# A change to a kernel

A Trainium2 kernel in raw Bass. Each change is traced through the code before it is run; then its result is given, and at the end why.

## The inputs

From the reference program:

~~~python
D_MODEL = 2048
BATCH = 1
SEQ = 256
DEPTH = 1
CHUNK = 64
EPS = 1e-6
ATTN_WIDTH = D_MODEL // 2
HEAD_DIM = 64
N_Q_HEADS = ATTN_WIDTH // HEAD_DIM
N_KV_HEADS = max(1, N_Q_HEADS // 8)
Q_PER_KV = N_Q_HEADS // N_KV_HEADS
WINDOW = 128
WINDOW_CHUNKS = max(1, WINDOW // CHUNK)
KEY_BLOCK = WINDOW_CHUNKS * CHUNK
RET_WIDTH = D_MODEL - ATTN_WIDTH
RET_HEAD_DIM = 256
N_RET_HEADS = RET_WIDTH // RET_HEAD_DIM
D_FF = 4 * D_MODEL
KV_WIDTH = N_KV_HEADS * HEAD_DIM
IN_COLS = ATTN_WIDTH + 2 * KV_WIDTH + 4 * RET_WIDTH
N_MOD = 6
kernel_name = "hybrid_swa_sink_retention_block"
_drawn_inputs = setup_inputs
def setup_inputs(seed: int = 0) -> dict:
    key = jax.random.key(seed)
    ks = jax.random.split(key, 16)
    f32 = jnp.float32
    nrm = lambda k, shape, s: jax.random.normal(k, shape, f32) * s
    return {
        "x": nrm(ks[0], (BATCH, SEQ, D_MODEL), 1.0),
        "c": nrm(ks[1], (BATCH, D_MODEL), 1.0),
        "w_ada": nrm(ks[2], (DEPTH, D_MODEL, N_MOD * D_MODEL), 0.5 * D_MODEL ** -0.5),
        "b_ada": nrm(ks[3], (DEPTH, N_MOD * D_MODEL), 0.01),
        "g_mix": 1.0 + nrm(ks[4], (DEPTH, D_MODEL), 0.02),
        "w_in": nrm(ks[5], (DEPTH, D_MODEL, IN_COLS), D_MODEL ** -0.5),
        "beta_attn": 1.0 + nrm(ks[6], (DEPTH, ATTN_WIDTH), 0.02),
        "sinks": nrm(ks[7], (DEPTH, N_Q_HEADS), 1.0),
        "g_ret": 1.0 + nrm(ks[8], (DEPTH, RET_WIDTH), 0.02),
        "w_out": nrm(ks[9], (DEPTH, D_MODEL, D_MODEL), D_MODEL ** -0.5),
        "g_ffn": 1.0 + nrm(ks[10], (DEPTH, D_MODEL), 0.02),
        "w1": nrm(ks[11], (DEPTH, D_MODEL, D_FF), D_MODEL ** -0.5),
        "w2": nrm(ks[12], (DEPTH, D_FF, D_MODEL), D_FF ** -0.5),
        "g_final": 1.0 + nrm(ks[13], (D_MODEL,), 0.02),
    }
def setup_inputs(seed=0):
    import zlib
    import numpy as np
    out = dict(_drawn_inputs(seed))
    spreads = {}
    factors = {'b_ada': 2.878,
     'g_mix': 5.408,
     'beta_attn': 25.723,
     'sinks': 8.0,
     'g_ret': 38.336,
     'g_ffn': 18.901,
     'g_final': 7.88}
    for name, (base, spread) in spreads.items():
        noise = np.random.default_rng([zlib.crc32(name.encode()), seed]).standard_normal(out[name].shape)
        drawn = base * np.exp(spread * noise) if base else spread * noise
        out[name] = __import__('jax').numpy.asarray(drawn.astype(out[name].dtype))
    for name, factor in factors.items():
        out[name] = (out[name] * factor).astype(out[name].dtype)
    return out
~~~

## The kernel

This version passes the check below. Parts that the changes do not touch are left out, as marked.

~~~python
from contextlib import ExitStack
import numpy as np
import concourse.bass as bass
from concourse import mybir
F32 = mybir.dt.float32
F32R = mybir.dt.float32r
ACT = mybir.ActivationFunctionType
ALU = mybir.AluOpType
AX_X = mybir.AxisListType.X
P = 128
D = 2048
T = 256
TT = T // P
KT = D // P
CHUNK = 64
HEAD = 64
# ... lines 17 to 25 left out
STAGES = 4
FEAT_COLS = 256
TOK_COLS = 512
STRIPS = D // TOK_COLS
# ... lines 30 to 35 left out
JOBS = [("feat", KV0)]
# ... lines 37 to 42 left out
J_Q, J_QKR, J_VR, J_GR, J_OA, J_OR, J_MLP = 1, 5, 13, 15, 17, 21, 25
N_GROUPS = [4 if kind == "tok" else 2 for kind, _ in JOBS]
FIRST = [sum(N_GROUPS[:j]) for j in range(len(JOBS) + 1)]
SUPER = FF // D
G_MLP = FIRST[J_MLP]
F_JOBS = D // FEAT_COLS
B_GROUPS = 2 * F_JOBS
T_GROUPS = 4
SH1, SC1, GT1, SH2, SC2, GT2 = (n * D for n in range(6))
# ... lines 52 to 57 stand in the diff
def build(nc, x, c, w_ada, b_ada, g_mix, w_in, beta_attn, sinks, g_ret, w_out, g_ffn, w1, w2,
          g_final, consts, decay_in, out):
    with ExitStack() as ctx:
# ... lines 61 to 66 left out
        def sb(name, shape, dt, offset):
            return nc.alloc_sbuf_tensor_at(name, shape, dt, offset=offset)
        def sem(name):
            return ctx.enter_context(nc.semaphore(name))
        x_sb = sb("x_sb", [P, TT, D], F32, region(16))
        act_hl = sb("act_hl", [P, KT, 2 * T], F32R, region(32))
        y_at = region(32)
        xn_T = sb("xn_T", [P, KT, T], F32, y_at)
        xn = sb("xn", [P, TT, D], F32, y_at + 16384)
# ... lines 76 to 82 stand in the diff
        w_lo = sb("w_lo", [P, 2, G], F32R, region(16))
        acc = sb("acc", [P, 2, D], F32, region(16))
        ada = sb("ada", [P, 2, D], F32, region(16))
# ... lines 86 to 89 left out
        f_acc = sb("f_acc", [P, TT, D], F32, r_at)
# ... lines 91 to 96 left out
        tmp = sb("tmp", [P, 2, T], F32, region(2))
# ... lines 98 to 101 left out
        small = sb("small", [P, 352], F32, region(1.375))
        assert place["at"] <= 229368
        vec_T = small[:, 0:64]
        scale1, shift1, scale2, shift2 = (small[:, 64 + 16 * n:80 + 16 * n] for n in range(4))
# ... lines 106 to 109 left out
        rstd = small[:, 216:218]
        mean_sq = small[:, 218:220]
# ... lines 112 to 116 left out
        p_inv = small[:, 240:244]
        bn6 = small[:, 244:292]
        bn2 = small[:, 292:308]
        gn_rstd = small[:, 308:316]
# ... lines 121 to 126 stand in the diff
        decay_loaded, gfin_loaded, out_stored = map(sem, ("decay_loaded", "gfin_loaded", "out_stored"))
        bias_loaded = [sem(f"bias_loaded{n}") for n in range(2)]
        stage_full = [sem(f"stage_full{n}") for n in range(STAGES)]
        ada_full = [sem(f"ada_full{n}") for n in range(2)]
        hi_ready = sem("hi_ready")
        lo_ready = sem("lo_ready")
# ... lines 133 to 143 stand in the diff
            sem, ("probs_turned", "probs_T_ready", "pv_done", "att_hi", "att_ready"))
# ... lines 145 to 154 stand in the diff
        w1_v = w1[0].rearrange("(k p) n -> p k n", p=P)
        w2_v = w2[0].rearrange("(k p) n -> p k n", p=P)
        x_v = x[0].rearrange("(t p) n -> p t n", p=P)
        out_v = out[0].rearrange("(t p) n -> p t n", p=P)
# ... lines 159 to 166 left out
        def ada_before(g):
            return min(48, g - g // 7)
        block = ctx.enter_context(nc.Block())
        @block.sync
        def _(sp):
            for n in range(PRE):
                col, k = FIRST_UNITS[n % 2][0], n // 2
# ... lines 174 to 185 stand in the diff
            for j in range(J_MLP):
# ... lines 187 to 204 stand in the diff
            def w2_block(s, g0):
                with sp.Fori(0, STRIPS) as n:
                    for q in range(T_GROUPS):
# ... lines 208 to 227 stand in the diff
            def start_sum(col, a):
                nonlocal zeroed
                nc.gpsimd.memset(acc[:, a, :], 0.0).then_inc(acc_zeroed, 1)
                zeroed += 1
                pool.wait_ge(acc_zeroed, zeroed)
                pool.dma_start(acc[0:1, a, :], b_ada[0:1, col:col + D]).then_inc(bias_loaded[a], 16)
                biased[a] += 1
# ... lines 235 to 242 stand in the diff
                start_sum(col, a)
                pool.wait_ge(bias_loaded[a], 16 * biased[a])
# ... lines 245 to 260 stand in the diff
            act.dma_start(vec_rows[V_FFN:V_FFN + KT, :], g_ffn.rearrange("a (k p) -> (a k) p", p=P)).then_inc(vec_loaded, 16)
            act.dma_start(vec_rows[V_BETA:V_BETA + 8, :], beta_attn.rearrange("a (k p) -> (a k) p", p=P)).then_inc(vec_loaded, 16)
            act.dma_start(vec_rows[V_GRET:V_GRET + 8, :], g_ret.rearrange("a (k p) -> (a k) p", p=P)).then_inc(vec_loaded, 16)
            act.dma_start(vec_rows[V_C:V_C + KT, :], c.rearrange("a (k p) -> (a k) p", p=P)).then_inc(vec_loaded, 16)
            act.dma_start(cst[:, :], consts).then_inc(cst_loaded, 16)
            act.dma_start(x_sb[:, :, :], x_v).then_inc(x_loaded, 16)
            act.dma_start(sink_row, sinks.to_broadcast([P, 16])).then_inc(sinks_loaded, 16)
            act.wait_ge(x_loaded, 16)
            for t in range(TT):
                nc.scalar.activation(act_hl[:, 4 * t:4 * t + 4, :], x_sb[:, t, :].rearrange("p (k n) -> p k n", k=4), ACT.Square,
                                     accum_out=sq_sum[:, t:t + 1]).then_inc(squares, 1)
            def root(dst, src, n):
                act.wait_ge(var_ready, n)
                nc.scalar.activation(dst, src, ACT.Sqrt).then_inc(std_ready, 1)
            root(std, mean_sq, 1)
            for r in range(8):
# ... lines 277 to 288 stand in the diff
                    act.wait_ge(group_used, g - 1)
# ... lines 290 to 295 stand in the diff
                for t in range(TT):
                    act.wait_ge(squares, squared[0])
                    nc.scalar.activation(junk, x_sb[:, t, n * 512:(n + 1) * 512], ACT.Square,
                                         accum_out=sq_sum[:, 4 * t + n:4 * t + n + 1]).then_inc(squares, 1)
                    squared[0] += 1
            def copy_cross(used, pair):
                act.wait_ge(group_used, used)
# ... lines 303 to 315 left out
            def copy_probs_T(b):
# ... lines 317 to 319 left out
                nc.scalar.activation(probs_T[:, 256:768], ps[:, 2, :], ACT.Copy).then_inc(probs_T_ready, 1)
                nc.scalar.activation(probs_T[:, 0:256], ps[:, 3, 0:256], ACT.Copy).then_inc(probs_T_ready, 1)
            def attention_head(b):
                act.wait_ge(pv_done, b + 1)
                if b == 0:
                    act.wait_ge(act_ready, KT)
                nc.scalar.activation(attn_hl[:, b, 0:T], ps[:, 3, 256:512], ACT.Copy, scale=vec_T[:, V_BETA + b:V_BETA + b + 1]).then_inc(att_hi, 1)
            def retention_head(h):
                act.wait_ge(ret_turned, h + 1)
                if h == 0:
                    act.wait_ge(group_used, FIRST[J_OA])
                for e in range(2):
                    k = 2 * h + e
                    nc.scalar.activation(act_hl[:, PAIRS + k, 0:T], ps[:, h, e * T:(e + 1) * T], ACT.Copy,
# ... lines 334 to 340 stand in the diff
                        b = j - J_QKR - 2
                        if 0 <= b < PAIRS:
# ... lines 343 to 349 left out
                        if j == 1:
                            act.wait_ge(kv_spread, 1)
                            nc.scalar.activation(k_dup[:, :, :], ps[:, 0, :].rearrange("p (k n) -> p k n", k=2), ACT.Copy,
                                                 scale=float(HEAD) ** -0.5).then_inc(scaled_keys, 1)
# ... lines 354 to 356 left out
                        if JOBS[j - 1][0] == "tok" and J_GR <= j - 1 < J_OA:
                            n = j - 1 - J_GR
                            act.wait_ge(group_used, FIRST[j])
                            pair = (j - 1) % 2
                            if n == 0:
                                act.wait_ge(scores_done, PAIRS)
                            nc.scalar.activation(gate[:, :, n * 512:(n + 1) * 512], ps_job[:, 2 * pair:2 * pair + 2, :], ACT.Exp,
                                                 scale=-1.0).then_inc(gate_exp, 1)
# ... lines 365 to 373 left out
                        retention_head(1)
                    if j == J_OA + 3 and q == 0:
# ... lines 376 to 400 stand in the diff
            def hidden_head(n, k0):
                act.wait_ge(hid_f32, n + 1)
                nc.scalar.activation(hid_hl[:, bass.ds(k0, 2), 0:T], tmp[:, :, :], ACT.Copy).then_inc(hid_hi, 1)
            PB = J_MLP % 2
# ... lines 405 to 414 left out
            def w1_rest(n0, g0, fill0, with_ada=False):
                with act.Fori(0, F_JOBS // 2 - 1) as m:
                    for u in range(4):
                        jj, q = u // 2, u % 2
# ... lines 419 to 427 left out
            def w2_block(g0, fill0, n_last, last):
                for jj in range(STRIPS):
                    for q in range(T_GROUPS):
                        u = 4 * jj + q
                        round_group(g0 + u, (G_MLP + u) % STAGES, u % 2, fill0(q) + jj)
                        if jj == 0 and q == 0:
                            hidden_cross(n_last, g0, (PB + 1) % 2)
                        if jj == 0 and q == 1:
# ... lines 436 to 441 stand in the diff
                g1 = G_MLP + 32 + s * 32
                fill1 = lambda u: (PRE + G_MLP + 32 + u) // STAGES + 1 + s * 8
                n1 = 8 + s * 8
                w1_first(n1, g1, fill1, True)
                w1_rest(n1, g1, fill1)
            gl = G_MLP + 16 + 32 * (SUPER - 1)
# ... lines 448 to 453 stand in the diff
            pe.wait_ge(cst_loaded, 16)
            nc.tensor.transpose(ps[:, 0, 0:64], vec_rows[:, :], ident[0:64, 0:64]).then_inc(vec_turned, 1)
            def turn_normed(src, first):
# ... lines 457 to 467 stand in the diff
                            last = nc.tensor.transpose(ps[:, r % 4, e * T + t * P:e * T + (t + 1) * P], src[:, t, k * P:(k + 1) * P], ident)
                    last.then_inc(turned, 1)
            pe.wait_ge(normed, 1)
# ... lines 471 to 564 left out
            def spread_gate(n, bank):
                nc.tensor.matmul(ps[:, bank, :], ones[:, :], acc[:, 0, n * 512:(n + 1) * 512], start=True, stop=True).then_inc(gate_spread, 1)
            for j in range(J_MLP):
                kind = JOBS[j][0]
                for q in range(N_GROUPS[j]):
                    g = FIRST[j] + q
                    pe.wait_ge(lo_ready, PRE + g + 1)
# ... lines 572 to 578 stand in the diff
                        pe.wait_ge(ret_ready, 4 * q + 4)
                    if kind == "feat":
                        feature_group(8 * q, g % 2, j % 2, q == 1)
                    elif kind == "tok":
# ... lines 583 to 615 left out
                    if j >= J_OR and q == 0:
                        n = j - J_OR
                        if n == 0:
# ... lines 619 to 630 stand in the diff
            def w1_two(g, j, first):
                for jj in range(2):
                    for q in range(2):
                        u = 2 * jj + q
                        pe.wait_ge(lo_ready, PRE + 1 + u + g)
# ... lines 636 to 642 stand in the diff
                    w1_two(g0, j0, True)
                    with pe.Fori(1, F_JOBS // 2) as m:
                        w1_two(g0 + m * 4, j0 + m * 2, False)
                else:
                    with pe.Fori(0, F_JOBS // 2) as m:
                        w1_two(g0 + m * 4, j0 + m * 2, False)
            def w2_block(g0, j0, blocks_done, last):
                for jj in range(STRIPS):
                    for q in range(T_GROUPS):
                        pe.wait_ge(lo_ready, PRE + 1 + 4 * jj + q + g0)
                        if q == 0:
                            pe.wait_ge(evacuated, j0 + jj - 1)
                        if jj == 0 and q == 0:
                            pe.wait_ge(hid_ready, blocks_done - 1)
                        if jj == 0 and q == T_GROUPS - 1:
                            pe.wait_ge(hid_ready, blocks_done)
                        token_group(hid_hl, 4 * q, q % 2, (PB + jj) % 2, q == 0, q == T_GROUPS - 1)
                        if last and q == 0:
# ... lines 661 to 667 stand in the diff
                w2_block(G_MLP + 16 + s * 32, J_MLP + 8 + s * 12, 8 + s * 8, False)
                w1_block(G_MLP + 32 + s * 32, J_MLP + 12 + s * 12, False)
            w2_block(G_MLP + 16 + 32 * (SUPER - 1), J_MLP + 8 + 12 * (SUPER - 1), 8 * SUPER, True)
        @block.vector
        def _(dve):
            steps = [0]
            def link(ins):
                steps[0] += 1
                ins.then_inc(vec_step, 1)
                dve.wait_ge(vec_step, steps[0])
# ... lines 678 to 680 left out
            def sum_tile(n):
                a, k = n % 2, n // 2
                dve.wait_ge(stage_full[n % STAGES], 16 * (n // STAGES + 1))
                if k:
                    dve.wait_ge(lo_ready, n - 1)
                else:
                    dve.wait_ge(bias_loaded[a], 16)
                nc.vector.scalar_tensor_tensor(out=acc[:, a, :], in0=stage[:, n % STAGES, :], scalar=vec_T[:, V_C + k:V_C + k + 1],
                                               in1=acc[:, a, :], op0=ALU.mult, op1=ALU.add).then_inc(lo_ready, 1)
# ... lines 690 to 699 stand in the diff
                        last = nc.vector.tensor_scalar(xn[:, t, :], x_sb[:, t, :], rstd[:, t:t + 1], None, ALU.mult)
# ... lines 701 to 707 stand in the diff
                    for t in range(TT):
                        nc.vector.tensor_copy(s4[:, :, t, :], sink_row.rearrange("p (b e) -> p b e", e=2))
                        link(nc.vector.tensor_scalar(n4[:, :, t, :], sink_row.rearrange("p (b e) -> p b e", e=2), -1.0, None, ALU.mult))
            dve.wait_ge(mod_summed, 1)
            nc.vector.scalar_tensor_tensor(out=scale1, in0=ps[:, 0, 0:KT], scalar=1.0, in1=vec_T[:, V_MIX:V_MIX + KT],
                                           op0=ALU.add, op1=ALU.mult).then_inc(mod_ready, 1)
            dve.wait_ge(mod_summed, 2)
# ... lines 715 to 738 stand in the diff
            def logits(b):
                dve.wait_ge(scores_done, b + 1)
                for t in range(TT):
# ... lines 742 to 785 left out
            def group_stats():
# ... lines 787 to 793 left out
                for i in range(2 * RET_HEADS):
                    steps[0] += 1
                    nc.vector.bn_aggr(bn2[:, 2 * i:2 * i + 2], bn6[:, 6 * i:6 * i + 6]).then_inc(vec_step, 1)
                dve.wait_ge(vec_step, steps[0])
                nc.vector.tensor_scalar(gn_var, bn2.rearrange("p (i m) -> p i m", m=2)[:, :, 1], EPS, None, ALU.add).then_inc(var_ready, 1)
            def group_norm(h):
# ... lines 800 to 805 stand in the diff
                    steps[0] += 1
                    nc.vector.scalar_tensor_tensor(out=s, in0=ps[:, h, t * 256:(t + 1) * 256], scalar=bn2[:, 2 * i:2 * i + 1],
                                                   in1=s, op0=ALU.subtract, op1=ALU.mult).then_inc(vec_step, 1)
                dve.wait_ge(vec_step, steps[0])
                for t in range(TT):
# ... lines 811 to 813 left out
                    if t == 0:
                        steps[0] += 1
                        last.then_inc(vec_step, 1)
                last.then_inc(ret_normed, 1)
            def retention_tail(h):
                dve.wait_ge(ret_hi, 2 * h + 2)
                for e in range(2):
                    k = 2 * h + e
# ... lines 822 to 835 stand in the diff
                kind = JOBS[j][0]
                if kind == "feat":
                    if j == 0:
                        dst = tmp[:, :, :]
# ... lines 840 to 844 left out
                elif kind == "tok" and j < J_GR:
                    n = j - J_VR
                    dve.wait_ge(group_used, used)
                    nc.vector.tensor_copy(v_ret[:, :, n * 512:(n + 1) * 512], ps_job[:, 2 * pair:2 * pair + 2, :]).then_inc(evacuated, 1)
                elif kind == "tok":
                    silu_gate(j - J_GR, pair)
                elif kind == "out_attn":
                    n = j - J_OA
                    dve.wait_ge(group_used, used)
# ... lines 854 to 864 stand in the diff
                            attention_tail(b)
                        if j >= 1:
                            take_out(j - 1)
                        if j == 1:
                            dve.wait_ge(kv_spread, 2)
                            nc.vector.tensor_copy(v_att[:, :, :], ps[:, 1, 0:256].rearrange("p (t n) -> p t n", t=2)).then_inc(kv_ready, 1)
# ... lines 871 to 891 left out
                        retention_tail(0)
                    if j == J_OA + 2 and q == 1:
# ... lines 894 to 918 stand in the diff
                dve.wait_ge(evacuated, j_done)
                nc.vector.scalar_tensor_tensor(out=tmp[:, :, :], in0=tmp[:, :, :], scalar=0.0, in1=tmp[:, :, :],
                                               op0=ALU.max, op1=ALU.mult).then_inc(hid_f32, 1)
            def hidden_tail(n, k0):
                dve.wait_ge(hid_hi, n + 1)
                nc.vector.tensor_tensor(hid_hl[:, bass.ds(k0, 2), T:2 * T], tmp[:, :, :], hid_hl[:, bass.ds(k0, 2), 0:T].bitcast(F32),
                                        ALU.subtract).then_inc(hid_ready, 1)
            N_FEAT = J_VR
# ... lines 927 to 932 stand in the diff
                    for jj in range(2):
                        for q in range(2):
                            u = 2 * jj + q
# ... lines 936 to 952 left out
            def w2_block(g0, j0, n_last, last):
                for jj in range(STRIPS):
                    for q in range(T_GROUPS):
                        u = 4 * jj + q
                        split_group(g0 + u, (G_MLP + u) % STAGES, u % 2, g0 + u + 1)
                        if jj == 0 and q == 0:
                            hidden(n_last, N_FEAT + 1 + n_last, j0, (PB + 1) % 2)
                        if jj == 0 and q == 1:
# ... lines 961 to 969 stand in the diff
                w2_block(G_MLP + 16 + s * 32, J_MLP + 8 + s * 12, 7 + s * 8, False)
                w1_first(8 + s * 8, G_MLP + 32 + s * 32, J_MLP + 12 + s * 12, True)
# ... lines 972 to 986 stand in the diff
    tok = np.arange(T)
    consts = np.zeros((P, P + 384), np.float32)
# ... lines 989 to 1014 left out
~~~

## The check

Each version is built for the chip and then run in the instruction-level simulator with its race detector on. The run must end, and the outputs must be finite and agree with the reference within bounds. A version can fail by a data race, a semaphore race, a deadlock, NaN or inf, wrong values, a read of memory that it has not written, or a refusal by the build. The simulator fills memory that was never written with NaN and refuses most reads of bytes that still belong to an earlier tile.

## Change 1, to the kernel above

~~~diff
--- before.py
+++ after.py
@@ -52,6 +52,8 @@
 FIRST_UNITS = [(SC1, 0), (SH1, 1)]
 POOL_UNITS = [(GT1, 0), (SH2, 1), (SC2, 1), (GT2, 0)]
 PRE = 2 * KT
+VEC_PIECES = [(0, 0), (0, 1), (0, 2), (0, 3), (1, 0), (1, 1)]
+POOL_PIECES = [(1, 2), (1, 3)]
 V_MIX, V_FFN, V_BETA, V_GRET, V_C = 0, 16, 32, 40, 48
 def key_count(t):
     return P * (t + 1)
@@ -76,7 +78,8 @@
         attn_hl = sb("attn_hl", [P, PAIRS, 2 * T], F32R, y_at)
         qk_ret = sb("qk_ret", [P, 2 * PAIRS, T], F32, y_at + 16384)
         y_part = sb("y_part", [P, TT, D], F32, y_at + 16384)
-        xn2 = sb("xn2", [P, TT, D], F32, y_at)
+        xn2 = sb("xn2", [P, TT, D], F32, y_at + 16384)
+        h2_T = sb("h2_T", [P, KT, T], F32, y_at)
         hid_hl = sb("hid_hl", [P, KT, 2 * T], F32R, y_at)
         stage = sb("stage", [P, STAGES, G], F32, region(32))
         w_hi = sb("w_hi", [P, 2, G], F32R, region(16))
@@ -121,6 +124,7 @@
         d_sink = small[:, 316:320]
         gn_var, gn_std = small[:, 320:328], small[:, 328:336]
         std = small[:, 336:338]
+        newton = small[:, 338:346]
         ps_job = ctx.enter_context(nc.psum_tensor("ps_job", [P, 4, 512], F32))
         ps = ctx.enter_context(nc.psum_tensor("ps", [P, 4, 512], F32))
         vec_loaded, x_loaded, cst_loaded, sinks_loaded = map(sem, ("vec_loaded", "x_loaded", "cst_loaded", "sinks_loaded"))
@@ -133,11 +137,11 @@
         group_used = sem("group_used")
         evacuated = sem("evacuated")
         cross_copied = sem("cross_copied")
-        acc_zeroed, ada_scaled, ada_used, ones_set, pool_scaled = map(
-            sem, ("acc_zeroed", "ada_scaled", "ada_used", "ones_set", "pool_scaled"))
+        acc_zeroed, ada_scaled, ada_used, ones_set, act_scaled = map(
+            sem, ("acc_zeroed", "ada_scaled", "ada_used", "ones_set", "act_scaled"))
         vec_turned, vec_ready, mod_summed, mod_ready = map(sem, ("vec_turned", "vec_ready", "mod_summed", "mod_ready"))
         squares, normed, turned, turned_out = map(sem, ("squares", "normed", "turned", "turned_out"))
-        mod_hi, act_ready = map(sem, ("mod_hi", "act_ready"))
+        h_ready, mod_hi, act_ready = map(sem, ("h_ready", "mod_hi", "act_ready"))
         kv_spread, kv_ready, scaled_keys = map(sem, ("kv_spread", "kv_ready", "scaled_keys"))
         scores_done, logits_ready, exp_done, probs_ready = map(sem, ("scores_done", "logits_ready", "exp_done", "probs_ready"))
         probs_turned, probs_T_ready, pv_done, att_hi, att_ready = map(
@@ -145,10 +149,11 @@
         qk_done, qk_decayed, gate_exp, ret_done, ret_normed = map(
             sem, ("qk_done", "qk_decayed", "gate_exp", "ret_done", "ret_normed"))
         ret_turned, ret_hi, ret_ready = map(sem, ("ret_turned", "ret_hi", "ret_ready"))
-        gate_spread, x_updated, hid_f32, hid_hi, hid_ready, pool_out = map(
-            sem, ("gate_spread", "x_updated", "hid_f32", "hid_hi", "hid_ready", "pool_out"))
+        gate_spread, gate_copied, x_updated, hid_f32, hid_hi, hid_ready, pool_out = map(
+            sem, ("gate_spread", "gate_copied", "x_updated", "hid_f32", "hid_hi", "hid_ready", "pool_out"))
         vec_step = sem("vec_step")
         out_ready = sem("out_ready")
+        f_zeroed = sem("f_zeroed")
         var_ready, std_ready = map(sem, ("var_ready", "std_ready"))
         w_in_v = w_in[0].rearrange("(k p) n -> p k n", p=P)
         w_out_v = w_out[0].rearrange("(k p) n -> p k n", p=P)
@@ -174,12 +179,6 @@
                 if n >= STAGES:
                     sp.wait_ge(lo_ready, n - STAGES + 1)
                 sp.dma_start(stage[:, n % STAGES, :], w_ada[0, k * P:(k + 1) * P, col:col + D]).then_inc(stage_full[n % STAGES], 16)
-            def load_ada(n):
-                col = POOL_UNITS[n // KT][0]
-                if n >= 2:
-                    sp.wait_ge(ada_used, n - 1)
-                k = n % KT
-                sp.dma_start(ada[:, n % 2, :], w_ada[0, k * P:(k + 1) * P, col:col + D]).then_inc(ada_full[n % 2], 16)
             def load_group(src, slot, read):
                 sp.wait_ge(lo_ready, read)
                 sp.dma_start(stage[:, slot, :].rearrange("p (k n) -> p k n", k=src.shape[1]), src).then_inc(stage_full[slot], 16)
@@ -187,18 +186,14 @@
                 for q in range(N_GROUPS[j]):
                     g = FIRST[j] + q
                     load_group(group_source(j, q), g % STAGES, PRE + g - STAGES + 1)
-                    for n in range(ada_before(g), ada_before(g + 1)):
-                        load_ada(n)
                     if g == FIRST[J_GR]:
                         sp.wait_ge(pv_done, PAIRS)
                         sp.dma_start(decay[:, :, :], decay_in.rearrange("h p n -> p h n")).then_inc(decay_loaded, 16)
-            def w1_groups(row, g0, tile=None):
+            def w1_groups(row, g0):
                 for u in range(4):
                     src = w1_v[:, 8 * (u % 2):8 * (u % 2) + 8, bass.ds(row + FEAT_COLS * (u // 2), FEAT_COLS)]
                     g = g0 + u
                     load_group(src, (G_MLP + u) % STAGES, PRE + g - STAGES + 1)
-                    if tile is not None:
-                        load_ada(tile + u)
             def w1_block(s, g0):
                 with sp.Fori(0, F_JOBS // 2) as m:
                     w1_groups(s * D + m * (2 * FEAT_COLS), g0 + m * 4)
@@ -208,20 +203,22 @@
                         src = w2_v[:, bass.ds(s * KT + 4 * q, 4), bass.ds(n * TOK_COLS, TOK_COLS)]
                         g = g0 + n * T_GROUPS + q
                         load_group(src, (G_MLP + q) % STAGES, PRE + g - STAGES + 1)
-            for m in range(F_JOBS // 2):
-                w1_groups(m * 2 * FEAT_COLS, G_MLP + 4 * m, 3 * KT + 4 * m)
+            w1_block(0, G_MLP)
             with sp.Fori(0, SUPER - 1) as s:
                 w2_block(s, G_MLP + 16 + s * 32)
                 w1_block(s + 1, G_MLP + 32 + s * 32)
             w2_block(SUPER - 1, G_MLP + 16 + (SUPER - 1) * 32)
             sp.wait_ge(mod_ready, 4)
             sp.dma_start(acc[:, 1, :], g_final.rearrange("(a n) -> a n", a=1).to_broadcast([P, D])).then_inc(gfin_loaded, 16)
-            for n in range(2):
-                sp.wait_ge(out_ready, n + 1)
-                sp.dma_start(out_v[:, 0, n * 1024:(n + 1) * 1024], x_sb[:, 0, n * 1024:(n + 1) * 1024]).then_inc(out_stored, 16)
-                sp.wait_ge(pool_out, n + 1)
-                sp.dma_start(out_v[:, 1, n * 1024:(n + 1) * 1024], x_sb[:, 1, n * 1024:(n + 1) * 1024]).then_inc(out_stored, 16)
-            sp.wait_ge(out_stored, 64)
+            def store(t, n):
+                sp.dma_start(out_v[:, t, n * TOK_COLS:(n + 1) * TOK_COLS], x_sb[:, t, n * TOK_COLS:(n + 1) * TOK_COLS]).then_inc(out_stored, 16)
+            for i, (t, n) in enumerate(VEC_PIECES):
+                sp.wait_ge(out_ready, i + 1)
+                store(t, n)
+                if i % 3 == 2:
+                    sp.wait_ge(pool_out, i // 3 + 1)
+                    store(*POOL_PIECES[i // 3])
+            sp.wait_ge(out_stored, 16 * TT * STRIPS)
         @block.gpsimd
         def _(pool):
             zeroed, biased = 0, [0, 0]
@@ -235,8 +232,17 @@
             for col, a in FIRST_UNITS:
                 start_sum(col, a)
             nc.gpsimd.memset(ones[:, :], 1.0).then_inc(ones_set, 1)
+            def load_tile(n):
+                u, k = n // KT, n % KT
+                col = POOL_UNITS[u][0]
+                pool.dma_start(ada[:, n % 2, :], w_ada[0, k * P:(k + 1) * P, col:col + D]).then_inc(ada_full[n % 2], 16)
+            pool.wait_ge(lo_ready, PRE - STAGES)
+            load_tile(0)
+            load_tile(1)
             for u, (col, a) in enumerate(POOL_UNITS):
                 if col == GT2:
+                    pool.wait_ge(squares, 2 + 2 * STRIPS)
+                    nc.gpsimd.memset(f_acc[:, :, :], 0.0).then_inc(f_zeroed, 1)
                     pool.wait_ge(gate_spread, STRIPS)
                 else:
                     pool.wait_ge(mod_summed, u + 1)
@@ -245,16 +251,15 @@
                 for k in range(KT):
                     n = u * KT + k
                     pool.wait_ge(ada_scaled, n + 1)
-                    if k:
-                        pool.wait_ge(ada_used, n)
                     nc.gpsimd.tensor_tensor(acc[:, a, :], ada[:, n % 2, :], acc[:, a, :], ALU.add).then_inc(ada_used, 1)
+                    pool.wait_ge(ada_used, n + 1)
+                    if n + 2 < KT * len(POOL_UNITS):
+                        load_tile(n + 2)
             pool.wait_ge(gfin_loaded, 16)
-            pool.wait_ge(normed, 3)
-            for n in range(2):
-                cols = slice(n * 1024, (n + 1) * 1024)
-                nc.gpsimd.tensor_scalar(x_sb[:, 1, cols], x_sb[:, 1, cols], rstd[:, 1:2], None, ALU.mult).then_inc(pool_scaled, 1)
-                pool.wait_ge(pool_scaled, n + 1)
-                nc.gpsimd.tensor_tensor(x_sb[:, 1, cols], x_sb[:, 1, cols], acc[:, 1, cols], ALU.mult).then_inc(pool_out, 1)
+            for i, (t, n) in enumerate(POOL_PIECES):
+                cols = slice(n * TOK_COLS, (n + 1) * TOK_COLS)
+                pool.wait_ge(act_scaled, i + 1)
+                nc.gpsimd.tensor_tensor(x_sb[:, t, cols], x_sb[:, t, cols], acc[:, 1, cols], ALU.mult).then_inc(pool_out, 1)
         @block.scalar
         def _(act):
             act.dma_start(vec_rows[V_MIX:V_MIX + KT, :], g_mix.rearrange("a (k p) -> (a k) p", p=P)).then_inc(vec_loaded, 16)
@@ -277,12 +282,6 @@
                 act.wait_ge(turned, r + 1)
                 nc.scalar.activation(xn_T[:, 2 * r:2 * r + 2, :], ps[:, r % 4, :].rearrange("p (k n) -> p k n", k=2),
                                      ACT.Copy).then_inc(turned_out, 1)
-            act.wait_ge(mod_ready, 2)
-            act.wait_ge(turned_out, 8)
-            act.wait_ge(squares, 2)
-            for k in range(KT):
-                nc.scalar.activation(act_hl[:, k, 0:T], xn_T[:, k, :], ACT.Identity, bias=shift1[:, k:k + 1],
-                                     scale=scale1[:, k:k + 1]).then_inc(mod_hi, 1)
             def round_group(g, slot, ring, i_fill):
                 act.wait_ge(stage_full[slot], 16 * i_fill)
                 if not isinstance(g, int) or g >= 2:
@@ -290,6 +289,18 @@
                 nc.scalar.activation(w_hi[:, ring, :], stage[:, slot, :], ACT.Copy).then_inc(hi_ready, 1)
             def static_group(g):
                 round_group(g, g % STAGES, g % 2, (PRE + g) // STAGES + 1)
+            static_group(0)
+            for q in range(4):
+                act.wait_ge(h_ready, 4 * q + 4)
+                if q == 0:
+                    act.wait_ge(squares, 2)
+                nc.scalar.activation(act_hl[:, 4 * q:4 * q + 4, 0:T], xn_T[:, 4 * q:4 * q + 4, :], ACT.Copy).then_inc(mod_hi, 1)
+            static_group(1)
+            def copy_gate(n, spread):
+                act.wait_ge(gate_spread, spread)
+                if spread > 1:
+                    act.wait_ge(x_updated, spread - 1)
+                nc.scalar.activation(tmp.rearrange("p a n -> p (a n)"), ps[:, n % 2, :], ACT.Copy).then_inc(gate_copied, 1)
             squared = [TT]
             def row_squares(n, junk):
                 act.wait_ge(x_updated, (squared[0] - TT) // TT + 1)
@@ -334,7 +345,8 @@
                                          scale=vec_T[:, V_GRET + k:V_GRET + k + 1]).then_inc(ret_hi, 1)
             for j in range(J_MLP):
                 for q in range(N_GROUPS[j]):
-                    static_group(FIRST[j] + q)
+                    if FIRST[j] + q >= 2:
+                        static_group(FIRST[j] + q)
                     for n in range(ada_before(FIRST[j] + q - 1) if j + q else 0, ada_before(FIRST[j] + q)):
                         scale_tile(n, n % 2, n % KT, n // 2 + 1)
                     if q == 0:
@@ -376,25 +388,25 @@
                         retention_head(2)
                     if j == J_OA + 3 and q == 1:
                         retention_head(3)
-                    if j > J_OR and q == 1:
+                    if j > J_OR and q == 0:
                         row_squares(j - 1 - J_OR, v_ret[:, 0, 0:512])
+                    if j >= J_OR and q == 0:
+                        copy_gate(j - J_OR, j - J_OR + 1)
+            static_group(G_MLP)
             row_squares(STRIPS - 1, v_ret[:, 0, 0:512])
             root(std, mean_sq, 3)
-            assert G_MLP % 2 == 0
-            round_group(G_MLP, G_MLP % STAGES, 0, (PRE + G_MLP) // STAGES + 1)
-            round_group(G_MLP + 1, (G_MLP + 1) % STAGES, 1, (PRE + G_MLP + 1) // STAGES + 1)
+            static_group(G_MLP + 1)
             act.wait_ge(mod_ready, 4)
-            act.wait_ge(group_used, G_MLP)
             for k in range(KT):
                 if k % 2 == 0:
                     act.wait_ge(turned, 8 + k // 2 + 1)
-                nc.scalar.activation(act_hl[:, k, 0:T], ps[:, (k // 2) % 4, (k % 2) * T:(k % 2 + 1) * T], ACT.Identity,
-                                     bias=shift2[:, k:k + 1], scale=scale2[:, k:k + 1]).then_inc(mod_hi, 1)
+                nc.scalar.activation(h2_T[:, k, :], ps[:, (k // 2) % 4, (k % 2) * T:(k % 2 + 1) * T], ACT.Identity,
+                                     bias=shift2[:, k:k + 1], scale=scale2[:, k:k + 1]).then_inc(h_ready, 1)
             def fills(g0, u):
                 return (PRE + g0 + u) // STAGES + 1
             def hidden_cross(n, used, pair):
                 if isinstance(n, int) and n == 0:
-                    act.wait_ge(act_ready, 2 * KT)
+                    act.wait_ge(x_updated, STRIPS)
                 else:
                     act.wait_ge(hid_ready, n)
                 copy_cross(used, pair)
@@ -436,6 +448,10 @@
                             hidden_head(n_last, KT - 2)
                         if last and jj > 0 and q == 1:
                             row_squares(jj - 1, act_hl[:, 0, :])
+                        if last and q == 2:
+                            if jj == 0:
+                                act.wait_ge(hid_ready, n_last + 1)
+                            copy_gate(jj, STRIPS + jj + 1)
             with act.Fori(0, SUPER - 1) as s:
                 g0 = G_MLP + 16 + s * 32
                 w2_block(g0, lambda q: (PRE + G_MLP + 16 + q) // STAGES + 1 + s * 8, 7 + s * 8, False)
@@ -448,6 +464,10 @@
             w2_block(gl, lambda q: (PRE + gl + q) // STAGES + 1, 8 * SUPER - 1, True)
             row_squares(STRIPS - 1, act_hl[:, 0, :])
             root(std, mean_sq, 4)
+            act.wait_ge(normed, 2 + STRIPS)
+            for t, n in POOL_PIECES:
+                cols = slice(n * TOK_COLS, (n + 1) * TOK_COLS)
+                nc.scalar.activation(x_sb[:, t, cols], x_sb[:, t, cols], ACT.Copy, scale=rstd[:, t:t + 1]).then_inc(act_scaled, 1)
         @block.tensor
         def _(pe):
             pe.wait_ge(vec_loaded, 80)
@@ -457,11 +477,12 @@
                 for r in range(8):
                     if first and r == 0:
                         pe.wait_ge(vec_ready, 1)
-                    if r >= 4:
-                        if first:
-                            pe.wait_ge(turned_out, r - 3)
-                        else:
-                            pe.wait_ge(act_ready, KT + 2 * (r - 4) + 2)
+                    if not first and r % 2 == 0:
+                        pe.wait_ge(normed, 2 + r // 2)
+                    if r >= 4 and first:
+                        pe.wait_ge(turned_out, r - 3)
+                    elif r >= 4:
+                        pe.wait_ge(h_ready, KT + 2 * (r - 4) + 2)
                     for e in range(2):
                         for t in range(TT):
                             k = 2 * r + e
@@ -572,7 +593,7 @@
                     if q == 0 and j >= 2:
                         pe.wait_ge(evacuated, j - 1)
                     if j == 0:
-                        pe.wait_ge(act_ready, 8 * (q + 1))
+                        pe.wait_ge(act_ready, 2 * (q + 1))
                     if j == J_OA and q == 0:
                         pe.wait_ge(att_ready, PAIRS)
                     if j == J_OR:
@@ -619,12 +640,11 @@
                             pe.wait_ge(ret_ready, 2 * RET_HEADS)
                             pe.wait_ge(ada_used, KT)
                         if n >= 2:
-                            pe.wait_ge(x_updated, n - 1)
+                            pe.wait_ge(gate_copied, n - 1)
                         spread_gate(n, n % 2)
                     if j == J_MLP - 1 and q == 0:
                         pe.wait_ge(ada_used, 3 * KT)
                         sum_mod(1, 3, 0)
-            pe.wait_ge(normed, 2)
             pe.wait_ge(mod_ready, 4)
             turn_normed(xn2, False)
             PB = J_MLP % 2
@@ -636,7 +656,7 @@
                         if q == 0:
                             pe.wait_ge(evacuated, j - 1 + jj)
                         if first and jj == 0:
-                            pe.wait_ge(act_ready, KT + 8 * (q + 1))
+                            pe.wait_ge(act_ready, 4 + 2 * (q + 1))
                         feature_group(8 * q, u % 2, (PB + jj) % 2, q == 1)
             def w1_block(g0, j0, first):
                 if first:
@@ -661,7 +681,7 @@
                             if jj == 0:
                                 pe.wait_ge(ada_used, 4 * KT)
                             if jj >= 2:
-                                pe.wait_ge(x_updated, STRIPS + jj - 1)
+                                pe.wait_ge(gate_copied, STRIPS + jj - 1)
                             spread_gate(jj, jj % 2)
             w1_block(G_MLP, J_MLP, True)
             with pe.Fori(0, SUPER - 1) as s:
@@ -690,10 +710,15 @@
             def row_norm(total, roots):
                 nc.vector.tensor_scalar(mean_sq, total, 1.0 / D, EPS, ALU.mult, ALU.add).then_inc(var_ready, 1)
                 dve.wait_ge(std_ready, roots)
-                return nc.vector.reciprocal(rstd, std)
+                link(nc.vector.reciprocal(rstd, std))
+                return refine(rstd, mean_sq, newton[:, 0:2])
+            def refine(r, v, step):
+                link(nc.vector.tensor_tensor(step, r, r, ALU.mult))
+                link(nc.vector.scalar_tensor_tensor(out=step, in0=step, scalar=-0.5, in1=v, op0=ALU.mult, op1=ALU.mult))
+                return nc.vector.scalar_tensor_tensor(out=r, in0=step, scalar=1.5, in1=r, op0=ALU.add, op1=ALU.mult)
             for n in range(PRE):
                 sum_tile(n)
-                if n == 5:
+                if n == 11:
                     dve.wait_ge(squares, 2)
                     link(row_norm(sq_sum[:, 0:2], 1))
                     for t in range(TT):
@@ -701,7 +726,7 @@
                         if t == 0:
                             link(last)
                     last.then_inc(normed, 1)
-                if n == 7:
+                if n == 14:
                     dve.wait_ge(sinks_loaded, 16)
                     s4 = sink4.rearrange("p (b t e) -> p b t e", b=PAIRS, t=2)
                     n4 = nsink4.rearrange("p (b t e) -> p b t e", b=PAIRS, t=2)
@@ -715,24 +740,29 @@
             nc.vector.tensor_copy(shift1, ps[:, 1, 0:KT]).then_inc(mod_ready, 1)
             dve.wait_ge(mod_ready, 2)
             dve.wait_ge(turned_out, 8)
-            def modulate_tail(source, scale, shift, done):
-                for k in range(0, KT, 2):
-                    dve.wait_ge(mod_hi, done + k + 2)
-                    if k:
-                        dve.wait_ge(act_ready, done + k)
-                    for e in range(2):
-                        w = nc.vector.scalar_tensor_tensor(out=tmp[:, e, :], in0=source(k + e), scalar=scale[:, k + e:k + e + 1],
-                                                           in1=act_hl[:, k + e, 0:T].bitcast(F32), op0=ALU.mult, op1=ALU.subtract)
-                    link(w)
-                    for e in range(2):
-                        nc.vector.tensor_scalar(act_hl[:, k + e, T:2 * T], tmp[:, e, :], shift[:, k + e:k + e + 1], None,
-                                                ALU.add).then_inc(act_ready, 1)
+            def modulate(q):
+                for k in range(4 * q, 4 * q + 4):
+                    nc.vector.tensor_scalar(xn_T[:, k, :], xn_T[:, k, :], scale1[:, k:k + 1], shift1[:, k:k + 1],
+                                            ALU.mult, ALU.add).then_inc(h_ready, 1)
+            def modulated_tail(source, q, hi):
+                dve.wait_ge(mod_hi, hi)
+                nc.vector.tensor_tensor(act_hl[:, 4 * q:4 * q + 4, T:2 * T], source[:, 4 * q:4 * q + 4, :],
+                                        act_hl[:, 4 * q:4 * q + 4, 0:T].bitcast(F32), ALU.subtract).then_inc(act_ready, 1)
             def split_group(g, slot, ring, n_hi):
                 dve.wait_ge(hi_ready, n_hi)
                 if not isinstance(g, int) or g >= 2:
                     dve.wait_ge(group_used, g - 1)
                 nc.vector.tensor_tensor(w_lo[:, ring, :], stage[:, slot, :], w_hi[:, ring, :].bitcast(F32), ALU.subtract).then_inc(lo_ready, 1)
-            modulate_tail(lambda k: xn_T[:, k, :], scale1, shift1, 0)
+            modulate(0)
+            modulate(1)
+            modulated_tail(xn_T, 0, 1)
+            modulated_tail(xn_T, 1, 2)
+            split_group(0, 0, 0, 1)
+            modulate(2)
+            modulate(3)
+            modulated_tail(xn_T, 2, 3)
+            modulated_tail(xn_T, 3, 4)
+            split_group(1, 1, 1, 2)
             def sum_cross(dst, pair, crossed):
                 dve.wait_ge(cross_copied, crossed)
                 nc.vector.tensor_tensor(dst, ps_job[:, 2 * pair:2 * pair + 2, 0:T], tmp[:, :, :], ALU.add).then_inc(evacuated, 1)
@@ -800,6 +830,7 @@
                 if h == 0:
                     dve.wait_ge(std_ready, 2)
                     link(nc.vector.reciprocal(gn_rstd, gn_std))
+                    link(refine(gn_rstd, gn_var, newton))
                 for t in range(TT):
                     i = 2 * h + t
                     s = gate[:, t, h * RET_HEAD:(h + 1) * RET_HEAD]
@@ -822,14 +853,26 @@
                     nc.vector.scalar_tensor_tensor(out=act_hl[:, PAIRS + k, T:2 * T], in0=ps[:, h, e * T:(e + 1) * T],
                                                    scalar=vec_T[:, V_GRET + k:V_GRET + k + 1], in1=act_hl[:, PAIRS + k, 0:T].bitcast(F32),
                                                    op0=ALU.mult, op1=ALU.subtract).then_inc(ret_ready, 1)
-            def add_residual(part, n, j, pair, used, spread):
+            def gated_strip(part, n, spread):
                 s = slice(n * 512, (n + 1) * 512)
+                dve.wait_ge(gate_copied, spread)
+                gate_n = tmp.rearrange("p a n -> p (a n)")
+                steps[0] += 1
+                for t in range(TT):
+                    last = nc.vector.tensor_tensor(part[:, t, s], part[:, t, s], gate_n, ALU.mult)
+                    if t == 0:
+                        last.then_inc(vec_step, 1)
+                link(last)
+                link(nc.vector.tensor_tensor(x_sb[:, :, s], x_sb[:, :, s], part[:, :, s], ALU.add))
+            def add_residual(part, n, j, pair, used):
+                s = slice(n * 512, (n + 1) * 512)
+                gate_n = tmp.rearrange("p a n -> p (a n)")
                 dve.wait_ge(group_used, used)
-                nc.vector.tensor_tensor(part[:, :, s], part[:, :, s], ps_job[:, 2 * pair:2 * pair + 2, :], ALU.add).then_inc(evacuated, 1)
+                steps[0] += 1
+                nc.vector.tensor_tensor(part[:, 0, s], ps_job[:, 2 * pair, :], gate_n, ALU.mult).then_inc(vec_step, 1)
+                nc.vector.tensor_tensor(part[:, 1, s], ps_job[:, 2 * pair + 1, :], gate_n, ALU.mult).then_inc(evacuated, 1)
+                dve.wait_ge(vec_step, steps[0])
                 dve.wait_ge(evacuated, j + 1)
-                dve.wait_ge(gate_spread, spread)
-                for t in range(TT):
-                    link(nc.vector.tensor_tensor(part[:, t, s], part[:, t, s], ps[:, n % 2, :], ALU.mult))
                 nc.vector.tensor_tensor(x_sb[:, :, s], x_sb[:, :, s], part[:, :, s], ALU.add).then_inc(x_updated, 1)
             def take_out(j):
                 pair, used = j % 2, FIRST[j + 1]
@@ -854,11 +897,12 @@
                     nc.vector.tensor_copy(y_part[:, :, n * 512:(n + 1) * 512], ps_job[:, 2 * pair:2 * pair + 2, :]).then_inc(evacuated, 1)
                 else:
                     n = j - J_OR
-                    add_residual(y_part, n, j, pair, used, n + 1)
+                    add_residual(y_part, n, j, pair, used)
             for j in range(J_MLP):
                 for q in range(N_GROUPS[j]):
                     g = FIRST[j] + q
-                    split_group(g, g % STAGES, g % 2, g + 1)
+                    if g >= 2:
+                        split_group(g, g % STAGES, g % 2, g + 1)
                     if q == 0:
                         b = j - J_QKR - 2
                         if 0 <= b < PAIRS:
@@ -894,25 +938,26 @@
                         retention_tail(1)
                     if j == J_OA + 3:
                         retention_tail(2 + q)
+                    if j >= J_OR and q == 1:
+                        gated_strip(y_part, j - J_OR, j - J_OR + 1)
+            split_group(G_MLP, G_MLP % STAGES, 0, G_MLP + 1)
             take_out(J_MLP - 1)
+            dve.wait_ge(mod_summed, 4)
+            nc.vector.scalar_tensor_tensor(out=scale2, in0=ps[:, 3, 0:KT], scalar=1.0, in1=vec_T[:, V_FFN:V_FFN + KT],
+                                           op0=ALU.add, op1=ALU.mult).then_inc(mod_ready, 1)
             dve.wait_ge(squares, 2 + 2 * STRIPS)
             link(nc.vector.tensor_reduce(bn2[:, 0:2], sq_sum.rearrange("p (t n) -> p t n", t=TT), AX_X, ALU.add))
             link(row_norm(bn2[:, 0:2], 3))
-            for t in range(TT):
-                last = nc.vector.tensor_scalar(xn2[:, t, :], x_sb[:, t, :], rstd[:, t:t + 1], None, ALU.mult)
-                if t == 0:
-                    link(last)
-            last.then_inc(normed, 1)
-            dve.wait_ge(mod_summed, 4)
-            nc.vector.scalar_tensor_tensor(out=scale2, in0=ps[:, 3, 0:KT], scalar=1.0, in1=vec_T[:, V_FFN:V_FFN + KT],
-                                           op0=ALU.add, op1=ALU.mult).then_inc(mod_ready, 1)
-            nc.vector.memset(f_acc[:, :, :], 0.0).then_inc(vec_step, 1)
-            steps[0] += 1
-            split_group(G_MLP, G_MLP % STAGES, 0, G_MLP + 1)
+            for n in range(STRIPS):
+                cols = slice(n * TOK_COLS, (n + 1) * TOK_COLS)
+                nc.vector.tensor_scalar(xn2[:, 0, cols], x_sb[:, 0, cols], rstd[:, 0:1], None, ALU.mult)
+                nc.vector.tensor_scalar(xn2[:, 1, cols], x_sb[:, 1, cols], rstd[:, 1:2], None, ALU.mult).then_inc(normed, 1)
             split_group(G_MLP + 1, (G_MLP + 1) % STAGES, 1, G_MLP + 2)
-            dve.wait_ge(mod_ready, 4)
-            modulate_tail(lambda k: ps[:, (k // 2) % 4, (k % 2) * T:(k % 2 + 1) * T], scale2, shift2, KT)
-            dve.wait_ge(vec_step, steps[0])
+            dve.wait_ge(group_used, G_MLP)
+            for q in range(4):
+                dve.wait_ge(h_ready, KT + 4 * q + 4)
+                nc.vector.tensor_copy(act_hl[:, 4 * q:4 * q + 4, 0:T], h2_T[:, 4 * q:4 * q + 4, :]).then_inc(mod_hi, 1)
+                modulated_tail(h2_T, q, 4 + q + 1)
             PB = J_MLP % 2
             def hidden(n, crossed, j_done, pair):
                 sum_cross(tmp[:, :, :], pair, crossed)
@@ -927,6 +972,7 @@
             def add_strip(jj, used, pair):
                 s = slice(jj * 512, (jj + 1) * 512)
                 dve.wait_ge(group_used, used)
+                dve.wait_ge(f_zeroed, 1)
                 nc.vector.tensor_tensor(f_acc[:, :, s], f_acc[:, :, s], ps_job[:, 2 * pair:2 * pair + 2, :], ALU.add).then_inc(evacuated, 1)
             def w1_rest(n0, g0, j0):
                 with dve.Fori(0, F_JOBS // 2 - 1) as m:
@@ -961,9 +1007,11 @@
                             hidden_tail(n_last, KT - 2)
                         if jj > 0 and q == 0:
                             if last:
-                                add_residual(f_acc, jj - 1, j0 + jj - 1, (PB + jj - 1) % 2, g0 + 4 * jj, STRIPS + jj)
+                                add_residual(f_acc, jj - 1, j0 + jj - 1, (PB + jj - 1) % 2, g0 + 4 * jj)
                             else:
                                 add_strip(jj - 1, g0 + 4 * jj, (PB + jj - 1) % 2)
+                        if last and q == 3:
+                            gated_strip(f_acc, jj, STRIPS + jj + 1)
             w1_first(0, G_MLP, J_MLP, False)
             w1_rest(0, G_MLP, J_MLP)
             with dve.Fori(0, SUPER - 1) as s:
@@ -972,15 +1020,15 @@
                 w1_rest(8 + s * 8, G_MLP + 32 + s * 32, J_MLP + 12 + s * 12)
             gl, jl = G_MLP + 16 + 32 * (SUPER - 1), J_MLP + 8 + 12 * (SUPER - 1)
             w2_block(gl, jl, 8 * SUPER - 1, True)
-            add_residual(f_acc, STRIPS - 1, jl + 3, (PB + 3) % 2, gl + 16, 2 * STRIPS)
+            add_residual(f_acc, STRIPS - 1, jl + 3, (PB + 3) % 2, gl + 16)
             dve.wait_ge(squares, 2 + 4 * STRIPS)
             link(nc.vector.tensor_reduce(bn2[:, 0:2], sq_sum.rearrange("p (t n) -> p t n", t=TT), AX_X, ALU.add))
             row_norm(bn2[:, 0:2], 4).then_inc(normed, 1)
-            dve.wait_ge(normed, 3)
+            dve.wait_ge(normed, 2 + STRIPS)
             dve.wait_ge(gfin_loaded, 16)
-            for n in range(2):
-                cols = slice(n * 1024, (n + 1) * 1024)
-                nc.vector.scalar_tensor_tensor(out=x_sb[:, 0, cols], in0=x_sb[:, 0, cols], scalar=rstd[:, 0:1],
+            for t, n in VEC_PIECES:
+                cols = slice(n * TOK_COLS, (n + 1) * TOK_COLS)
+                nc.vector.scalar_tensor_tensor(out=x_sb[:, t, cols], in0=x_sb[:, t, cols], scalar=rstd[:, t:t + 1],
                                                in1=acc[:, 1, cols], op0=ALU.mult, op1=ALU.mult).then_inc(out_ready, 1)
 _INS = ["x", "c", "w_ada", "b_ada", "g_mix", "w_in", "beta_attn", "sinks", "g_ret", "w_out", "g_ffn", "w1", "w2", "g_final"]
 def shape_constants():
~~~

### Trace

1. Diff, in order.
   - Constants: VEC_PIECES has 6 strips, POOL_PIECES has 2.
   - Layout: `xn2` moves to `y_at + 16384`; `h2_T` is new at `y_at`; `newton` is `small[:, 338:346]`.
   - Semaphores: `act_scaled`, `h_ready`, `gate_copied` and `f_zeroed` are added; `pool_scaled` goes.
   - sync: `load_ada` is removed, w1 block 0 becomes a Fori, and stores are cut in strips.
   - gpsimd: `load_tile` DMAs into `ada`, memset of `f_acc`, final multiply only.
   - scalar: the high half of `act_hl` is copied four k at a time after `h_ready`; groups 0 and 1 move; `copy_gate` writes `tmp`; phase two writes `h2_T`; the final scale is added.
   - tensor: waits on `h_ready`, `normed`, `gate_copied`, and `act_ready` with new counts.
   - vector: `refine`, `modulate`, `modulated_tail`, `gated_strip`, new `add_residual`, strip-wise `xn2`, `f_zeroed`, final pieces.

2. Layout. `small` has 352 columns. `std` ends at 338 and `newton` ends at 346, so it fits. `h2_T` is 16·256·4 = 16384 bytes and ends where `xn2` begins; `xn2` is 2·2048·4 = 16384 bytes and ends at 32768. Could `h2_T` hit live `attn_hl`? ACT writes it after `act.wait_ge(turned, 8 + k // 2 + 1)`, and PE issues those transposes after every out_attn matmul. `y_part`, under `xn2`, is last read before `squares` reaches 10, which DVE awaits. Both close.

3. Ada tiles. Tiles 0 and 1 load first. After tile n, `pool.wait_ge(ada_used, n + 1)` precedes `load_tile(n + 2)` into the same slot n % 2. Trip n=0 reloads slot 0 after ada_used 1; trip n=30 loads tile 32; trip n=61 loads tile 63; n=62 and 63 load nothing. Each DMA raises `ada_full[n % 2]` by 16, and ACT's expected fill is n // 2 + 1. The next DMA on a slot follows consumption of the former, so no two in-flight fills share a count. This closes.

4. `f_acc` memset. It waits for `squares` 2 + 8 = 10, produced by ACT after the row_squares that write junk in `v_ret`. The first DVE reader waits `f_zeroed` 1. Could tile 48 starve ACT before `squares` reaches 10? The tile count before G_MLP is capped at 48, and row_squares(3) precedes the w1 loop. It closes on the printed lines.

5. First modulation. DVE waits `turned_out` 8, then modulate(0) and modulate(1) give h_ready 8. ACT waits 4 and then 8 and raises `mod_hi` to 1 and 2. DVE's modulated_tail 0 and 1 wait for mod_hi 1 and 2 and each makes one increment:
   `act_hl[:, 4 * q:4 * q + 4, 0:T].bitcast(F32), ALU.subtract).then_inc(act_ready, 1)`
   So act_ready is 2. Quarters 2 and 3 bring it to 4. PE at j=0 waits `2 * (q + 1)`, that is 2 and 4. These are met. DVE's split_group(0) waits hi_ready 1, which ACT's static_group(0) gave before its first h_ready wait. No cycle lies here.

6. Do all other readers of `act_ready` use the new scale? The removed code made one increment per k, 16 in the first phase and 32 in all. Waits printed:
   - PE at j=0: changed to 2 and 4.
   - PE in turn_normed: moved to `h_ready`.
   - PE in w1_two: changed to `4 + 2 * (q + 1)`, that is 6 and 8.
   - ACT in hidden_cross for n=0: moved to `x_updated, STRIPS`.
   - ACT in attention_head: `if b == 0:` then `act.wait_ge(act_ready, KT)`, with KT = 2048 // 128 = 16.
   The last stands between the hunk ending before `for t in range(TT)` of row_squares and the hunk at old line 334. No hunk touches it.

7. Can `act_ready` still reach 16? The first phase gives 4. The second gives four more from `modulated_tail(h2_T, q, 4 + q + 1)`, a total of 8. Could an unprinted line add 12? The old PE waits KT + 8 and KT + 16 and the new ones 4 + 2 and 4 + 4 count exactly the modulation increments, and attention and retention tails are awaited through `att_ready` and `ret_ready`. Nothing printed adds more, so 16 is out of reach.

8. Following ACT. The head calls are among left-out lines, but b=0 must run before out_attn, since PE holds `pe.wait_ge(att_ready, PAIRS)` at J_OA = 17. ACT's queue stops at the wait, with act_ready at 4. The other four increments come from DVE after split_group(G_MLP), which needs `hi_ready` from this same ACT queue. PE then lacks `lo_ready` for later groups, SP stops once its four slots are full, and Pool waits for `ada_scaled`. Every queue stays blocked.

9. Gate path, briefly. PE spreads into bank n % 2, and for n ≥ 2 waits gate_copied n − 1, the copy from that bank. copy_gate(n) waits x_updated n before reusing `tmp`. In the last w2 block, jj=0 waits hid_ready 32, after the last tail read of `tmp`; jj=3 waits x_updated 7. gated_strip adds two vec_step counts and two increments before its final link, plus that link's own: the first `steps[0] += 1` pairs with the t=0 increment. The counts agree. Sum: x += part·gate, then x += ps_job·gate, the same value as before.

10. `refine`. step = r², then −0.5·r²·v, then (step + 1.5)·r, a correct Newton step for 1/sqrt(v). Each read after write is linked, as the Trainium skill's VectorE page asks, since DRAIN does not make a same-engine read-after-write safe. `newton[:, 0:2]` matches `rstd`, and the eight-column form matches `gn_var`.

11. Ends. Pool multiplies after act_scaled 1 and 2, and ACT scales after `normed` 2 + 4 = 6, which DVE's last row_norm gives (1 + 4 + 1). Stores are 8 × 16 = 128 = `16 * TT * STRIPS`. Sound, but never reached.

12. Weighing. Layout, tile loads, gate copies and arithmetic close. One fault is certain on every schedule: the act_ready producer was coarsened from 16 increments to 4 while ACT's attention_head(0) still asks for 16. The forecast is that the run gets through the early projections and then stands still at attention_head(0).

Verdict before the run: it deadlocks (chance of passing: 3 in 100).

### Result

The version deadlocked.

~~~text
DeadlockException: Deadlock detected!
simulate(): machine quiescent with 15 timeline(s) still parked — deadlock:
  Core 0: ACT waits for DVE, DVE waits for ACT.
  The program has branches, so an instruction said to be still to come may never run.
  Core 0: ACT is stuck at I-918 (Activation, kernel.py:337): act_ready (Sem135) is 4 and must be >= 16. DVE I-5889 (TensorTensor, kernel.py:749) would add 1, but comes 303
~~~

## Trying a fix

Steps 6 to 8 already name this fault: the stuck wait is `act.wait_ge(act_ready, KT)` in attention_head(0), where the message shows act_ready at 4 and 16 required. The DVE instruction named at kernel.py:749 is the coarsened tail. The message is cut after "comes 303". The wait needs four.

~~~diff
--- before.py
+++ after.py
@@ -334,5 +334,5 @@
                 act.wait_ge(pv_done, b + 1)
                 if b == 0:
-                    act.wait_ge(act_ready, KT)
+                    act.wait_ge(act_ready, 4)
                 nc.scalar.activation(attn_hl[:, b, 0:T], ps[:, 3, 256:512], ACT.Copy, scale=vec_T[:, V_BETA + b:V_BETA + b + 1]).then_inc(att_hi, 1)
             def retention_head(h):
~~~

The first four tails raise act_ready to 4 with no help from ACT's later queue, so the wait ends. The fourth increment follows the last DVE read of xn_T, whose bytes attn_hl takes over, so the guard stays whole. The other printed act_ready waits already count quarters. The risk is a fault further on, in the reused tmp, h2_T or f_acc, where left-out lines share memory; the traced counts there agree, so a pass is likely. Chance of passing: 82 in 100.

The patched version passed the check.

The pass confirms that the run gets beyond attention_head(0) and that nothing later in the patched version fails the check; it was not run on a chip. The patch cures the fault: the wait still holds `attn_hl` back until the last tail has read `xn_T`, and it adds no order and gives up no part of the change. The printed lines show no other wait on `act_ready` to mend.

## Why change 1 failed

The deciding rule comes from the code: a threshold must be reachable by increments that do not depend on the waiter's later queue, behind the wait. Before the change, `modulate_tail` raised `act_ready` once per k, so the first modulation alone supplied the full `KT`. A chip would be harmed too: the Trainium skill's page on debugging hangs names an unsatisfiable set of semaphore waits as a cause of hangs.

The trace in hindsight. The verdict before the run was right. Steps 6 to 8 decided it and hold: the stale threshold, the smaller supply, and the queue that blocks the rest. Step 8 rested partly on left-out lines for where `attention_head` is called; the message settles that ACT reaches the wait. The trace named no second fault, and the patched version's pass fits its closing of the layout, ada-tile, gate and final-store doubts in the simulator.

To carry over. When a change makes one semaphore increment cover several units of work, list every wait on that semaphore on all engines, rare first-iteration branches included, and recount each threshold against the new total and against which increments can come before the wait.
